# A change to a kernel

A Trainium2 kernel in raw Bass. Each change is traced through the code before it is run; then its result is given, and at the end why.

## The inputs

From the reference program:

~~~python
D_MODEL = 1024
BATCH = 1
SEQ = 1024
DEPTH = 1
SB_HEADS = 8
SB_HEAD_DIM = 64
SB_WIDTH = SB_HEADS * SB_HEAD_DIM
MLA_HEADS = 4
MLA_NOPE_DIM = 128
MLA_ROPE_DIM = 64
MLA_QK_DIM = MLA_NOPE_DIM + MLA_ROPE_DIM
MLA_V_DIM = 128
MLA_Q_RANK = 384
MLA_KV_RANK = 256
MLA_WIDTH = MLA_HEADS * MLA_V_DIM
MIX_WIDTH = SB_WIDTH + MLA_WIDTH
IN_PROJ_WIDTH = 3 * SB_WIDTH + MLA_Q_RANK + MLA_KV_RANK + MLA_ROPE_DIM
D_FF = -(-8 * D_MODEL // (3 * 256)) * 256
N_MOD = 6
BLOCK_Q = 128
ROPE_THETA = 10000.0
EPS = 1e-6
kernel_name = "hymba_sb_mla_adaln_layer"
_drawn_inputs = setup_inputs
def setup_inputs(seed: int = 0) -> dict:
    key = jax.random.key(seed)
    ks = jax.random.split(key, 24)
    f32 = jnp.float32
    def w(k, shape, fan_in):
        return jax.random.normal(k, shape, f32) * (fan_in ** -0.5)
    def gain(k, n):
        return 1.0 + 0.01 * jax.random.normal(k, (DEPTH, n), f32)
    x = jax.random.normal(ks[0], (BATCH, SEQ, D_MODEL), f32)
    c = jax.random.normal(ks[1], (BATCH, D_MODEL), f32)
    offsets = jax.random.randint(ks[2], (BATCH, 1), 0, 512, dtype=jnp.int32)
    positions = offsets + jnp.arange(SEQ, dtype=jnp.int32)[None, :]
    return {
        "x": x,
        "c": c,
        "positions": positions,
        "w_ada": w(ks[3], (DEPTH, D_MODEL, N_MOD * D_MODEL), D_MODEL) * 0.5,
        "b_ada": 0.01 * jax.random.normal(ks[4], (DEPTH, N_MOD * D_MODEL), f32),
        "norm_attn": gain(ks[5], D_MODEL),
        "norm_ffn": gain(ks[6], D_MODEL),
        "w_in": w(ks[7], (DEPTH, D_MODEL, IN_PROJ_WIDTH), D_MODEL),
        "q_a_norm": gain(ks[8], MLA_Q_RANK),
        "w_q_up": w(ks[9], (DEPTH, MLA_Q_RANK, MLA_HEADS * MLA_QK_DIM), MLA_Q_RANK),
        "kv_a_norm": gain(ks[10], MLA_KV_RANK),
        "w_kv_up": w(ks[11], (DEPTH, MLA_KV_RANK, MLA_HEADS * (MLA_NOPE_DIM + MLA_V_DIM)), MLA_KV_RANK),
        "q_norm": gain(ks[12], MLA_QK_DIM),
        "k_nope_norm": gain(ks[13], MLA_NOPE_DIM),
        "k_rope_norm": gain(ks[14], MLA_ROPE_DIM),
        "out_norm_sb": gain(ks[15], SB_WIDTH),
        "out_norm_mla": gain(ks[16], MLA_WIDTH),
        "w_out": w(ks[17], (DEPTH, MIX_WIDTH, D_MODEL), MIX_WIDTH),
        "w_gate": w(ks[18], (DEPTH, D_MODEL, D_FF), D_MODEL),
        "w_up": w(ks[19], (DEPTH, D_MODEL, D_FF), D_MODEL),
        "w_down": w(ks[20], (DEPTH, D_FF, D_MODEL), D_FF),
    }
def setup_inputs(seed=0):
    import zlib
    import numpy as np
    out = dict(_drawn_inputs(seed))
    spreads = {}
    factors = {'b_ada': 3.931,
     'norm_attn': 8.0,
     'norm_ffn': 8.0,
     'q_a_norm': 8.0,
     'kv_a_norm': 8.0,
     'q_norm': 8.0,
     'k_nope_norm': 8.0,
     'k_rope_norm': 8.0,
     'out_norm_sb': 8.0,
     'out_norm_mla': 8.0}
    for name, (base, spread) in spreads.items():
        noise = np.random.default_rng([zlib.crc32(name.encode()), seed]).standard_normal(out[name].shape)
        drawn = base * np.exp(spread * noise) if base else spread * noise
        out[name] = __import__('jax').numpy.asarray(drawn.astype(out[name].dtype))
    for name, factor in factors.items():
        out[name] = (out[name] * factor).astype(out[name].dtype)
    return out
~~~

## The kernel

This version passes the check below. Parts that the changes do not touch are left out, as marked.

~~~python
import numpy as np
from contextlib import ExitStack
import concourse.bass as bass
from concourse import mybir
F32 = mybir.dt.float32
F32R = mybir.dt.float32r
BF16 = mybir.dt.bfloat16
I32 = mybir.dt.int32
ALU = mybir.AluOpType
ACT = mybir.ActivationFunctionType
AX = mybir.AxisListType
P = 128
S = 1024
# ... lines 14 to 16 left out
SBH, SBD = 8, 64
MH, NOPE, ROPE, VD = 4, 128, 64, 128
QK = NOPE + ROPE
# ... lines 20 to 25 left out
PRIME = 2
# ... lines 27 to 31 left out
N_IN = len(W_COLS)
N_UP = 5
N_OUT = KD
H_OUT = N_IN
H_GU = H_OUT + N_OUT
# ... lines 37 to 41 left out
        self.eng, self.sem, self.base, self.n, self.at = eng, sem, 0, 0, 0
# ... lines 43 to 50 left out
        self.at = self.base + i * per
    def end(self, times, per):
        assert self.n == per, (self.n, per)
        self.base, self.n = self.base + times * per, 0
        self.at = self.base
ORDER0 = [7, 1, 5, 3, 2, 4, 0, 6]
UNITS = [(e, i) for e in range(2) for i in ORDER0]
NU = len(UNITS)
LAG = 3
BLOCKS = [NT - i for _, i in UNITS]
# ... lines 61 to 67 stand in the diff
    base = 16512
    def at(name, shape, dt, kb):
        return nc.alloc_sbuf_tensor_at(name, shape, dt, offset=base + int(kb * 1024))
    ident = at("ident", [P, P], F32, 0)
    identb = at("identb", [P, P], BF16, 0.5)
    mask_sb = at("mask_sb", [P, P], BF16, 0.75)
    mask_mla = at("mask_mla", [P, P], BF16, 1.0)
    ones = at("ones", [P, P], F32, 1.5)
# ... lines 76 to 105 left out
    qkT = at("qkT", [P, 8, S], F32, 34)
# ... lines 107 to 120 left out
    UQH = at("UQH", [P, 3, MH * QK], F32R, 106)
    UQL = at("UQL", [P, 3, MH * QK], F32R, 115)
    UKH = at("UKH", [P, 2, D], F32R, 124)
# ... lines 124 to 135 left out
    VS = at("VS", [P, NT, SBH * SBD], F32, 82)
    pm = [at(f"pm{s}", [P, S], F32, 10 + 4 * s) for s in range(2)]
    pmT = [at(f"pmT{s}", [P, S], F32, 18 + 4 * s) for s in range(2)]
    KRH = [at("KRH0", [P, S], F32R, 26), at("KRH1", [P, S], F32R, 98)]
    KRL = [at("KRL0", [P, S], F32R, 30), at("KRL1", [P, S], F32R, 102)]
    mqH = [at(f"mqH{e}", [P, S], F32R, 106 + 16 * e) for e in range(2)]
    mqL = [at(f"mqL{e}", [P, S], F32R, 110 + 16 * e) for e in range(2)]
    mkH = [at(f"mkH{e}", [P, S], F32R, 114 + 16 * e) for e in range(2)]
    mkL = [at(f"mkL{e}", [P, S], F32R, 118 + 16 * e) for e in range(2)]
# ... lines 145 to 154 stand in the diff
    wT = [at(f"wT{s}", [P, S], F32, 167 + 4 * s) for s in range(2)]
    grow = at("grow", [P, 2, 512], F32, 176)
    o_sb = at("o_sb", [P, SBH * NT, SBD], F32, 190)
    mixH = at("mixH", [P, KD, S], F32R, 82)
    mixL = at("mixL", [P, KD, S], F32R, 114)
    junk = at("junk", [P, 512], F32, 98)
    ostage = [at(f"ostage{s}", [P, 2, 512], F32, 148 + 4 * s) for s in range(2)]
    x2 = at("x2", [P, KD, S], F32, 34)
# ... lines 163 to 174 left out
    ps = ctx.enter_context(nc.psum_tensor("ps", [P, 8, 512], F32))
    def pair(b, n=S):
        return ps[:, b:b + 2, :].rearrange("p b n -> p (b n)")[:, 0:n]
    names = """small_in pool_const trig_args trig_done silu_c_done x_sq x_add x_turned stat_ms stat_r stat_diag stat_bc acc1_done mod1_mm a1_done
        xr_done h_done hH_done hL_done split_h split_l pe_tile in_evac ada2_in ada_acc mod2_mm mod2_sum low_sq low_add low_mm low_done
        dve lh_done ll_done q_mm kv_mm q_sq k_sq q_ms q_r k_ms q_free kr_free rk_done kv_free k_scaled work_done tr_done
        t_act t_dve vt_mm vt_even vt_odd low_over kr_zero left_one kr_h kr_l
        m_h m_l m_qk m_max m_nm m_exp m_tr m_ta m_tv m_av m_o
        sk_zero s_h s_l s_qk s_nb s_b s_scan s_wd s_tr s_ta s_av s_o
        grow_in o_sq o_ms o_r o_scaled o_mm mix_h mix_l x2_in sqa_zero sqa_done x2_done x2_half half_mm x2_sq x2_spill r2_mm xn2_done h2H_done
        h2L_done silu_done t_done th_done tl_done d_mm xres_in y_done y_out""".split()
# ... lines 186 to 191 stand in the diff
        return n + 1 + PRIME
    def one(ap):
        return ap.rearrange("p o n -> p (o n)")
    def stick_heads(tt):
        return o_sb[:].rearrange("p (h v) n -> p h v n", v=NT)[:, :, ORDER0.index(tt), :]
    def by_heads(ap):
        return ap.rearrange("p (h n) -> p h n", n=SBD)
    def stick_out(i, v):
        if i == SBH // 2 - 1 and v >= NU - OUT_GROUP:
            return 6 + (v + 1) % 2, 0
        return 6 + v // OUT_GROUP % 2, v % OUT_GROUP * SBD
    def stick_copies(tt):
        v = NT + ORDER0.index(tt)
        whole = (SBH // 2 - 1) * NU // OUT_GROUP
# ... lines 206 to 225 left out
    def _(sp):
        def load_raw(r, par, i, src):
            if not (isinstance(r, int) and r < 2):
                sp.wait_ge(sem["split_h"], r - 1)
                sp.wait_ge(sem["split_l"], r - 1)
            sp.dma_start(raw[par % 2][:, 0:src.shape[-1]], src).then_inc(raw_in[par % 2], 16)
        sp.dma_start(cols[:], cols_d).then_inc(sem["small_in"], 16)
        sp.dma_start(rows[:], rows_d).then_inc(sem["small_in"], 16)
        sp.dma_start(pos_i[:], pos_d).then_inc(sem["small_in"], 16)
        for k in range(4):
            sp.dma_start(x_in[:, 2 * k:2 * k + 2, :], xT[2 * k:2 * k + 2].rearrange("j p n -> p j n")).then_inc(xin_in[k], 16)
        for j in range(2):
            load_raw(j, j, 0, win_d[j])
        for g in range(KD // 2):
            sp.dma_start(ada1[:, g], ada1_d[g]).then_inc(ada1_in[g], 16)
        step = 0
        for t0, n in SEGMENTS[:-1]:
            def body(i, t0=t0, step=step):
                for u in range(2):
                    load_raw(t0 + 2 + 2 * i + u, t0 + u, i, one(win_d[bass.ds(t0 + 2 + 2 * i + u, 1)].rearrange("o p n -> p o n")))
                sp.wait_ge(sem["ada_acc"], step + i + 1)
                sp.dma_start(ada2[:], one(ada2_d[bass.ds(step + i, 1)].rearrange("o p n -> p o n"))).then_inc(sem["ada2_in"], 16)
            repeat(sp, n, body)
            step += n
        for k in range(3):
# ... lines 251 to 263 stand in the diff
                load_raw(r + 2 * i, r, i, one(wout_d[bass.ds(2 + u + 2 * i, 1)].rearrange("o p n -> p o n")))
        for u in range(2):
            r = raw_index(H_GU) + u
            load_raw(r, r, 0, gu_d[u])
        sp.wait_ge(sem["x2_half"], 4)
        sp.dma_start(x2_d.rearrange("j p n -> p j n"), x2[:]).then_inc(sem["x2_spill"], 16)
        with sp.Fori(0, NF - 1) as i:
            for u in range(2):
                r = raw_index(H_GU) + 2 + u
                load_raw(r + 2 * i, r, i, one(gu_d[bass.ds(2 + u + 2 * i, 1)].rearrange("o p n -> p o n")))
        for hf in range(2):
            with sp.Fori(0, NF // 2) as i:
# ... lines 276 to 279 left out
    def _(pool):
        for n in ("q_r", "rk_done"):
            pool.sem_inc(sem[n], PRIME)
# ... lines 283 to 303 left out
        for j in range(KD):
            pool.wait_ge(sem["hH_done"], j + 1)
            nc.gpsimd.tensor_tensor(hL[:, j, :], x_in[:, j, :], hH[:, j, :], ALU.subtract).then_inc(sem["hL_done"], 1)
# ... lines 307 to 320 left out
                pool.wait_ge(sem["k_ms"], tt + 1)
                nc.gpsimd.tensor_tensor(rstd[:, u, 4:9], qms[:, u, 4:9], nhalf[:, 0:5], ALU.pow).then_inc(sem["rk_done"], 1)
        repeat(pool, NT // 2, head_rsqrt)
        pool.wait_ge(sem["low_over"], 1)
        for e in range(2):
            o = 64 * (1 - e)
            pool.memset(KRH[e][o:o + 64, :].bitcast(F32), 0.0).then_inc(sem["kr_zero"], 1)
            pool.memset(KRL[e][o:o + 64, :].bitcast(F32), 0.0).then_inc(sem["kr_zero"], 1)
# ... lines 329 to 337 stand in the diff
        for tt in range(NT):
            pool.wait_ge(sem["o_ms"], tt + 1)
            nc.gpsimd.tensor_tensor(ors[:, ORDER0[tt], :], oms[:, ORDER0[tt], :], nhalf[:, 0:2], ALU.pow).then_inc(sem["o_r"], 1)
        pool.wait_ge(sem["mix_l"], NT)
        pool.memset(sqa[:], 0.0).then_inc(sem["sqa_zero"], 1)
        for hf in range(2):
            rsqrt(3 + hf, 3, 4 * hf, 4 * hf + 4)
        for hf in range(2):
# ... lines 346 to 356 left out
    def _(act):
        for n in ("in_evac", "lh_done", "q_sq", "k_sq", "kv_free", "k_scaled", "t_act", "m_exp", "m_ta", "s_nb", "s_b", "s_ta", "silu_done"):
            act.sem_inc(sem[n], PRIME)
        A = nc.scalar.activation
        def split(h, par, i):
            r = raw_index(par)
            act.wait_ge(raw_in[r % 2], 16 * (r // 2 + 1) + 16 * i)
            act.wait_ge(sem["pe_tile"], after(h - 2))
            A(WH[par % 2][:], raw[r % 2][:], ACT.Copy).then_inc(sem["split_h"], 1)
        act.wait_ge(sem["small_in"], 48)
        A(silu_c[:], cols[:, C_C:C_C + KD], ACT.Silu).then_inc(sem["silu_c_done"], 1)
        for j in range(KD):
# ... lines 369 to 371 left out
            A(sq[j % 2][:] if j else sqs[:], x_in[:, j, :], ACT.Square).then_inc(sem["x_sq"], 1)
        split(0, 0, 0)
        split(1, 1, 0)
        act.wait_ge(sem["trig_args"], 1)
        A(trig[:], ang[:], ACT.Sin).then_inc(sem["trig_done"], 1)
        for j in range(KD):
            act.wait_ge(sem["xr_done"], j + 1)
            act.wait_ge(sem["a1_done"], j // 2 + 1)
            A(x_in[:, j, :], x_in[:, j, :], ACT.Identity, scale=a1[:, j:j + 1], bias=mod1[:, j:j + 1]).then_inc(sem["h_done"], 1)
            act.wait_ge(sem["h_done"], j + 1)
            A(hH[:, j, :], x_in[:, j, :], ACT.Copy).then_inc(sem["hH_done"], 1)
        def in_tile(t, par, i, dst, last=False):
            if not last:
                split(t + 1, par + 1, i)
            act.wait_ge(sem["pe_tile"], after(t))
            A(dst, pair(2 * (par % 2)), ACT.Copy).then_inc(sem["in_evac"], 1)
        def in_pair(t0, i):
            for u in range(2):
                t = t0 + 2 * i + u
                dst = one(lowT[:, bass.ds(t, 1), :]) if t0 < 6 else qkT[:, t - 6, :]
                in_tile(t, t0 + u, i, dst)
        split(2, 2, 0)
# ... lines 394 to 397 left out
        def low_square(k):
            if k >= 3:
                act.wait_ge(sem["low_add"], k - 2)
            A(sql[k if k < 3 else k - 2][:], lowT[:, k, :], ACT.Square).then_inc(sem["low_sq"], 1)
# ... lines 402 to 408 left out
        split(15, 15, 0)
        act.wait_ge(sem["low_done"], 5)
        in_tile(14, 14, 0, vT[:, 0, :], last=True)
        split(16, 16, 0)
        in_tile(15, 15, 0, vT[:, 1, :], last=True)
        split(17, 17, 0)
        def up_split(k):
            r = N_IN + k
            act.wait_ge(raw_in[r % 2], 16 * (r // 2 + 1))
            dst, src = (UQH[:, k, :], raw[r % 2][:, 0:MH * QK]) if k < 3 else (UKH[:, k - 3, :], raw[r % 2][:])
            A(dst, src, ACT.Copy).then_inc(sem["split_h"], 1)
# ... lines 420 to 428 left out
        def low_split(tt, s):
            act.wait_ge(sem["kv_mm"], after(tt - 2))
            A(LH[s][:], lowT[:, 0:5, bass.ds(tt * P, P)], ACT.Copy).then_inc(sem["lh_done"], 1)
        def turn_out(tt):
            act.wait_ge(sem["tr_done"], after(tt))
            A(QN[:, :, bass.ds(tt * P, P)], ps[:, 4, :].rearrange("p (h n) -> p h n", h=MH), ACT.Copy).then_inc(sem["t_act"], 1)
            A(QRK[:, :, bass.ds(tt * P, P)], ps[:, 6, 0:3 * P].rearrange("p (h n) -> p h n", h=3), ACT.Copy).then_inc(sem["t_act"], 1)
        def up_tile(tt, s, first=False, last=False):
            act.wait_ge(sem["q_mm"], after(tt))
            act.wait_ge(sem["tr_done"], after(tt - 2))
            A(work[s][:, 0:MH * QK].rearrange("p (b n) -> p b n", b=2), ps[:, 0:2, 0:384], ACT.Square).then_inc(sem["q_sq"], 1)
# ... lines 440 to 444 left out
            A(ksq[:, 0:512].rearrange("p (h n) -> p h n", h=MH), kv[:, :, 0, :], ACT.Square).then_inc(sem["k_sq"], 1)
            A(ksq[:, 512:576], ps[:, 7, 64:128], ACT.Square).then_inc(sem["k_sq"], 1)
            A(work[s][:, 768:896], kv[:, 0, 0, :], ACT.Copy).then_inc(sem["kv_free"], 1)
            A(work[s][:, 1024:1408].rearrange("p (h n) -> p h n", h=3), kv[:, 1:MH, 0, :], ACT.Copy).then_inc(sem["kv_free"], 1)
            A(one3(VM[:, bass.ds(tt, 1), :]), kv[:, :, 1, :], ACT.Copy).then_inc(sem["kv_free"], 1)
# ... lines 450 to 452 left out
            act.wait_ge(sem["kv_free"], 3 * tt + 3 + PRIME)
            for h in range(MH):
                o = 768 if h == 0 else 896 + 128 * h
                A(work[s][:, o:o + P], work[s][:, o:o + P], ACT.Copy, scale=rstd[:, s, 4 + h:5 + h]).then_inc(sem["k_scaled"], 1)
# ... lines 457 to 467 left out
        def values_out(tt):
            act.wait_ge(sem["vt_mm"], tt + 1)
            A(VS[:, tt, :], ps[:, tt, :], ACT.Copy).then_inc(sem["vt_even"], 1)
        def mla_split(p, e, t=slice(0, S)):
            if p or e:
                act.wait_ge(sem["m_qk"], PRIME if p == 0 else after(NU * (p - 1) + (7 if e == 0 else NU - 1)))
            if e == 0:
                A(mrH[p][:, t], QRK[:, p, t], ACT.Copy).then_inc(sem["m_h"], 1)
            A(mqH[e][:, t], QN[:, 2 * p + e, t], ACT.Copy).then_inc(sem["m_h"], 1)
            A(mkH[e][:, t], KN[:, 2 * p + e, t], ACT.Copy).then_inc(sem["m_h"], 1)
# ... lines 478 to 480 left out
        act.wait_ge(sem["t_act"], 2 * (NT - 1) + PRIME)
        act.wait_ge(sem["t_dve"], after(NT - 2))
        mla_split(0, 0, slice(0, S - P))
        turn_out(NT - 1)
        act.wait_ge(sem["t_act"], 2 * NT + PRIME)
        act.wait_ge(sem["t_dve"], after(NT - 1))
        act.sem_inc(sem["low_over"], 1)
        mla_split(0, 0, slice(S - P, S))
        for e in range(2):
            o = 64 * e
            A(KRH[e][o:o + 64, :], QRK[o:o + 64, 2, :], ACT.Copy).then_inc(sem["kr_h"], 1)
            values_out(4 + 2 * e)
        def mla_copy(u, v):
            act.wait_ge(sem["m_tr"], after(u))
            act.wait_ge(sem["m_av"], after(u - 2))
            n = G0[v] * P
            A(pmT[v % 2][:, 0:n], ps[:, 4, 0:n], ACT.Copy).then_inc(sem["m_ta"], 1)
        def stick_copy(u, v):
            act.wait_ge(sem["s_tr"], after(u))
# ... lines 500 to 512 stand in the diff
                    u, n = p * NU + v, BLOCKS[v] * P
                    act.wait_ge(sem["m_nm"], after(u))
                    act.wait_ge(sem["m_tr"], after(u - 2))
                    A(pm[v % 2][:, 0:n], pair(2 * (v % 2), n), ACT.Exp, bias=nmx[:, v:v + 1], scale=QK ** -0.5,
                      accum_out=den[:, v:v + 1]).then_inc(sem["m_exp"], 1)
                if v >= 2:
                    mla_copy(p * NU + v - 2, v - 2)
                if v == SPLIT1:
                    mla_split(p, 1)
                if v == SPLIT0:
# ... lines 523 to 538 stand in the diff
                    mla_squares(v)
                if last and v >= NU - 1:
                    tt = v - (NU - 1)
                    act.wait_ge(sem["s_o"], stick_copies(ORDER0[tt]) + PRIME)
                    act.wait_ge(sem["o_sq"], NT + tt)
                    stick_squares(ORDER0[tt])
                if v < NU:
                    u, n = i * NU + v, BLOCKS[v] * P
                    act.wait_ge(sem["s_qk"], after(u))
                    act.wait_ge(sem["s_scan"], after(u - 2))
                    A(omb[v % 2][:, 0:n], pair(2 * (v % 2), n), ACT.Sigmoid, scale=-(SBD ** -0.5)).then_inc(sem["s_nb"], 1)
                if v >= 2:
                    stick_copy(i * NU + v - 2, v - 2)
# ... lines 552 to 563 stand in the diff
            act.wait_ge(sem["s_o"], stick_copies(ORDER0[tt]) + PRIME)
            act.wait_ge(sem["o_sq"], NT + tt)
            stick_squares(ORDER0[tt])
        for tt in range(NT):
            if tt == 0:
                act.wait_ge(sem["o_sq"], 2 * NT)
            act.wait_ge(sem["o_mm"], tt + 1)
            A(mixH[:, :, tt * P:(tt + 1) * P], mix_banks(tt), ACT.Copy).then_inc(sem["mix_h"], 1)
        def out_tile(t, par, i):
            if par:
                split(H_OUT + t + 1, H_OUT + par + 1, i)
            act.wait_ge(sem["x2_done"], after(t))
            A(sq2[par % 2][:], one(x2[:, bass.ds(t, 1), :]), ACT.Square).then_inc(sem["x2_sq"], 1)
# ... lines 577 to 583 left out
        split(H_OUT + N_OUT - 1, H_OUT + N_OUT - 1, 0)
        def half_square(k):
            hf, u = k // 2, k % 2
            act.wait_ge(sem["x2_half"], k + 1)
            A(sq2[u][:, 512 * hf:512 * hf + 512], x2[:, KD - 2 + u, 512 * hf:512 * hf + 512], ACT.Square).then_inc(sem["x2_sq"], 1)
        for k in range(3):
            half_square(k)
        split(H_GU, H_GU, 0)
        for n in range(2 * KD):
            if n == 3:
                half_square(3)
                split(H_GU + 1, H_GU + 1, 0)
            hf, j = n // KD, n % KD
            act.wait_ge(sem["xn2_done"], n + 1)
            A(h2H[:, j, 512 * hf:512 * hf + 512], xn2[j % 2][:], ACT.Identity, bias=mod2[:, 8 + j:9 + j]).then_inc(sem["h2H_done"], 1)
        def gate(f, f0, i):
            if f0:
                split(H_GU + 2 * f + 1, H_GU + 2 * f0 + 1, 2 * i)
            else:
                split(H_GU + 2, H_GU + 2, 0)
            act.wait_ge(sem["pe_tile"], after(H_GU + 2 * f))
            act.wait_ge(sem["t_done"], after(f - 2))
            A(gs[f0 % 2][:], pair(4 * (f0 % 2)), ACT.Silu).then_inc(sem["silu_done"], 1)
            if f0:
                split(H_GU + 2 * f + 2, H_GU + 2 * f0 + 2, 2 * i)
        ffn_tiles(act, gate)
        def t_split(d, f, hf, s):
            act.wait_ge(sem["pe_tile"], after(H_DN + d - 2))
            A(TH[s][:], one(t_all[:, bass.ds(f, 1), 512 * hf:512 * hf + 512]), ACT.Copy).then_inc(sem["th_done"], 1)
        def down(d0, i, splits=2):
            for u in range(2):
                d, f = d0 + 2 * i + u, d0 % NF + 2 * i + u
                t_split(d, f, d0 // NF, u)
                if u < splits:
                    split(H_DN + d + 1, H_DN + d0 + u + 1, i)
# ... lines 619 to 623 left out
    def _(dve):
        for n in ("q_free", "kr_free", "work_done", "t_dve", "m_max", "m_nm", "m_tv", "m_o", "s_scan", "s_wd", "s_o", "t_done", "ll_done", "x2_done", "sqa_done"):
            dve.sem_inc(sem[n], PRIME)
        V = nc.vector
# ... lines 628 to 642 left out
        ch(V.tensor_scalar(turns[:], turns[:], magic, None, ALU.subtract))
# ... lines 644 to 658 left out
        def wsplit(h, par):
            r = raw_index(par)
            dve.wait_ge(sem["split_h"], h + (r - par) + 1)
            V.tensor_tensor(WL[par % 2][:], raw[r % 2][:], WH[par % 2][:], ALU.subtract).then_inc(sem["split_l"], 1)
# ... lines 663 to 683 left out
        wsplit(0, 0)
        wsplit(1, 1)
# ... lines 686 to 691 left out
        def scale_shift(g):
            dve.wait_ge(sem["mod1_mm"], g + 1)
            j = slice(2 * g, 2 * g + 2)
# ... lines 695 to 706 left out
        def in_pair(t0, i, step=None):
            for u in range(2):
                wsplit(t0 + 2 * i + u + 1, t0 + u + 1)
# ... lines 710 to 715 left out
        wsplit(2, 2)
# ... lines 717 to 737 left out
        def up_split(k):
            r = N_IN + k
            dve.wait_ge(sem["split_h"], r + 1)
            if k < 3:
                V.tensor_tensor(UQL[:, k, :], raw[r % 2][:, 0:MH * QK], UQH[:, k, :], ALU.subtract).then_inc(sem["split_l"], 1)
            else:
                V.tensor_tensor(UKL[:, k - 3, :], raw[r % 2][:], UKH[:, k - 3, :], ALU.subtract).then_inc(sem["split_l"], 1)
        for g in range(4):
            mod2_sum(g)
        wsplit(17, 17)
# ... lines 748 to 757 left out
        def low_split(tt, s):
            dve.wait_ge(sem["lh_done"], after(tt))
            V.tensor_tensor(LL[s][:], lowT[:, 0:5, bass.ds(tt * P, P)], LH[s][:], ALU.subtract).then_inc(sem["ll_done"], 1)
# ... lines 761 to 763 left out
        def up_tile(tt, s, first=False, last=False):
# ... lines 765 to 776 left out
            dve.wait_ge(sem["k_sq"], 2 * tt + 2 + PRIME)
# ... lines 778 to 787 left out
            dve.wait_ge(sem["q_free"], 4 * tt + 4 + PRIME)
            x = w[:, 0:5 * QK].rearrange("p (h n) -> p h n", h=5)[:, :, NOPE:QK].rearrange("p h (c n) -> p h c n", c=2)
            for c, dst in ((0, rope_c), (1, rope_s)):
                for hv in range(2):
                    tab = one(trig[:, bass.ds(tt, 1), c, :]).unsqueeze(1).broadcast_to([P, 5, HALF])
                    ch(V.tensor_tensor(dst[:, :, hv, :], x[:, :, hv, :], tab, ALU.mult))
            ch.sync()
            ch(V.tensor_tensor(rot[s][:, 0:5, 0:HALF], rope_c[:, :, 0, :], rope_s[:, :, 1, :], ALU.subtract))
# ... lines 796 to 814 left out
        def mla_split(p, e, t=slice(0, S), done=3):
# ... lines 816 to 818 left out
            for k, (lo, x, hi) in enumerate(ops):
                dve.wait_ge(sem["m_h"], done + 5 * p + 3 * e + k + 1)
                V.tensor_tensor(lo[:, t], x, hi[:, t], ALU.subtract).then_inc(sem["m_l"], 1)
        values_out(1)
        values_out(3)
        mla_split(0, 0, slice(0, S - P), 0)
        turn_out(NT - 1)
        mla_split(0, 0, slice(S - P, S))
        dve.wait_ge(sem["low_over"], 1)
        for e in range(2):
            o = 64 * e
            dve.wait_ge(sem["kr_h"], e + 1)
            V.tensor_tensor(KRL[e][o:o + 64, :], QRK[o:o + 64, 2, :], KRH[e][o:o + 64, :], ALU.subtract).then_inc(sem["kr_l"], 1)
            values_out(5 + 2 * e)
        def mla_copy(i, v):
            if BLOCKS[v] > 1:
                dve.wait_ge(sem["m_tr"], after(i * NU + v))
                dve.wait_ge(sem["m_av"], after(i * NU + v - 2))
# ... lines 837 to 848 stand in the diff
            for v in range(NU + 3):
                if v < NU:
                    u, n = p * NU + v, BLOCKS[v] * P
                    dve.wait_ge(sem["m_qk"], after(u))
                    V.reduce_max(mx[:, v:v + 1], pair(2 * (v % 2), n), axis=AX.X).then_inc(sem["m_max"], 1)
                    dve.wait_ge(sem["m_max"], maxima(p, v + 1, max(0, v - 3)))
                    V.tensor_scalar(nmx[:, v:v + 1], mx[:, v:v + 1], -(QK ** -0.5), None, ALU.mult).then_inc(sem["m_nm"], 1)
                if 2 <= v < NU + 2:
# ... lines 857 to 860 left out
                    dve.wait_ge(sem["m_av"], after(p * NU + k))
                    V.reciprocal(rden[:, k:k + 1], den[:, k:k + 1]).then_inc(sem["m_max"], 1)
                    dve.wait_ge(sem["m_max"], maxima(p, v + 1, k + 1))
                    V.tensor_scalar(o_mla[:, qt, (2 * p + e) * VD:(2 * p + e + 1) * VD], ps[:, 6 + k % 2, 0:VD], rden[:, k:k + 1], None, ALU.mult).then_inc(sem["m_o"], 1)
                if v == SPLIT1:
                    mla_split(p, 1)
                if v == SPLIT0:
                    if p == 0:
# ... lines 869 to 875 stand in the diff
                if v < NU:
                    u, n = i * NU + v, BLOCKS[v] * P
                    dve.wait_ge(sem["s_nb"], after(u))
                    dve.wait_ge(sem["s_wd"], after(u - 2))
                    V.tensor_tensor_scan(left[v % 2][:, 1:n], omb[v % 2][:, 0:n - 1], omb[v % 2][:, 0:n - 1], 1.0, ALU.mult, ALU.bypass).then_inc(sem["s_scan"], 1)
                if v < NU:
                    dve.wait_ge(sem["s_b"], after(u))
                    dve.wait_ge(sem["s_scan"], after(u))
                    V.tensor_tensor(beta[v % 2][:, 0:n], beta[v % 2][:, 0:n], left[v % 2][:, 0:n], ALU.mult).then_inc(sem["s_wd"], 1)
                if v >= 3:
                    k = v - 3
                    single = last and k >= NU - OUT_GROUP
                    if single or k % OUT_GROUP == OUT_GROUP - 1:
                        w = 1 if single else OUT_GROUP
# ... lines 890 to 903 stand in the diff
            dve.wait_ge(sem["o_sq"], NT + tt + 1)
            V.tensor_scalar(oms[:, ORDER0[tt], :], oss[:, ORDER0[tt], :], 1.0 / 512, EPS, ALU.mult, ALU.add).then_inc(sem["o_ms"], 1)
        for i in range(SBH // 2):
            stick(i, last=(i == SBH // 2 - 1))
        dve.wait_ge(sem["grow_in"], 16)
        for tt in range(3, NT):
            head_mean_squares(tt)
        for tt in range(NT + 1):
# ... lines 912 to 917 left out
            if tt >= 1:
                k = tt - 1
                dve.wait_ge(sem["mix_h"], k + 1)
                V.tensor_tensor(mixL[:, :, k * P:(k + 1) * P], mix_banks(k), mixH[:, :, k * P:(k + 1) * P], ALU.subtract).then_inc(sem["mix_l"], 1)
        dve.wait_ge(sem["x2_in"], 16)
        dve.wait_ge(sem["sqa_zero"], 1)
        def out_tile(t, par, b):
            if par:
                wsplit(H_OUT + t + 1, H_OUT + par + 1)
            dve.wait_ge(sem["pe_tile"], after(H_OUT + t))
            xt = one(x2[:, bass.ds(t, 1), :])
# ... lines 929 to 938 left out
        wsplit(H_OUT + N_OUT - 1, H_OUT + N_OUT - 1)
        def half_residual(k):
# ... lines 941 to 943 left out
            else:
                dve.wait_ge(sem["pe_tile"], after(H_OUT + N_OUT - 2 + u))
            t = slice(512 * hf, 512 * hf + 512)
            xt = x2[:, KD - 2 + u, t]
            V.scalar_tensor_tensor(xt, ps[:, 2 * u + hf, :], mod2[:, KD - 2 + u:KD - 1 + u], xt, ALU.mult, ALU.add).then_inc(sem["x2_half"], 1)
        def half_add(k):
            t = slice(512 * (k // 2), 512 * (k // 2) + 512)
# ... lines 951 to 953 left out
        def modulate_half(n):
            if n < 2 * KD:
# ... lines 956 to 960 left out
                V.scalar_tensor_tensor(xn2[j % 2][:], x2[:, j, 512 * hf:512 * hf + 512], a2[:, j:j + 1], ps[:, 6 + hf, :], ALU.mult, ALU.mult).then_inc(sem["xn2_done"], 1)
            if n >= 1:
                hf, j = (n - 1) // KD, (n - 1) % KD
                t = slice(512 * hf, 512 * hf + 512)
                dve.wait_ge(sem["h2H_done"], n)
                V.scalar_tensor_tensor(h2L[:, j, t], xn2[j % 2][:], mod2[:, 8 + j:9 + j], h2H[:, j, t], ALU.add, ALU.subtract).then_inc(sem["h2L_done"], 1)
        def half_means(hf):
            dve.wait_ge(sem["r2_mm"], hf + 1)
            t = slice(4 * hf, 4 * hf + 4)
# ... lines 970 to 980 left out
        wsplit(H_GU, H_GU)
        for n in range(2 * KD + 1):
# ... lines 983 to 985 left out
            if n == 4:
                wsplit(H_GU + 1, H_GU + 1)
# ... lines 988 to 993 left out
        def t_split(d, f, hf, s):
            dve.wait_ge(sem["th_done"], d + 1)
            V.tensor_tensor(TL[s][:], one(t_all[:, bass.ds(f, 1), 512 * hf:512 * hf + 512]), TH[s][:], ALU.subtract).then_inc(sem["tl_done"], 1)
        def gate(f, f0, i):
            if f0:
                wsplit(H_GU + 2 * f + 1, H_GU + 2 * f0 + 1)
            wsplit(H_GU + 2 * f + 2, H_GU + 2 * f0 + 2)
# ... lines 1001 to 1006 left out
        def down(d0, i, ahead=0, splits=2):
            for u in range(2):
                d, f = d0 + 2 * i + u, d0 % NF + 2 * i + u
                if u >= ahead:
                    t_split(d, f, d0 // NF, u)
                if u < splits:
                    wsplit(H_DN + d + 1, H_DN + d0 + u + 1)
# ... lines 1014 to 1019 left out
        for hf in range(2):
            if hf == 0:
                down(0, 0, ahead=1)
            else:
                wsplit(H_DN + NF + 2, H_DN + NF + 2)
# ... lines 1025 to 1031 left out
            for o in range(KD):
                if hf == 0 and o == 4:
                    down(NF, 0, ahead=1, splits=1)
                result(hf, o)
    @block.tensor
    def _(pe):
        for n in ("pe_tile", "q_mm", "kv_mm", "tr_done", "m_qk", "m_tr", "m_av", "s_qk", "s_tr", "s_av"):
            pe.sem_inc(sem[n], PRIME)
        mm = nc.tensor.matmul
        def three(out, lh, ll, rh, rl, first, last):
            mm(out, lh, rh, start=first, stop=False)
            mm(out, lh, rl, start=False, stop=False)
            return mm(out, ll, rh, start=False, stop=last)
        def proj_tile(h, par, b, XH, XL):
            pe.wait_ge(sem["split_l"], h + (raw_index(par) - par) + 1)
            s = par % 2
            for j in range(KD):
                for k, (l, r) in enumerate(((WH, XH), (WH, XL), (WL, XH))):
                    for hf in range(2):
                        last = mm(ps[:, b + hf, :], l[s][:, j * P:(j + 1) * P], r[:, j, 512 * hf:512 * hf + 512],
                                  start=(j == 0 and k == 0), stop=(j == KD - 1 and k == 2))
            last.then_inc(sem["pe_tile"], 1)
        def half_chunk(s, b, hf, j, XH, XL):
            w, t = slice(j * P, (j + 1) * P), slice(512 * hf, 512 * hf + 512)
            return three(ps[:, b + hf, :], WH[s][:, w], WL[s][:, w], XH[:, j, t], XL[:, j, t], j == 0, j == KD - 1)
        def broadcast(k, diag, b, halves=(0, 1)):
            pe.wait_ge(sem["stat_diag"], k + 1)
            for hf in halves:
                ins = mm(ps[:, b + hf, :], ones[:], diag[:, 4 * hf:4 * hf + 4, :].rearrange("p t n -> p (t n)"), start=True, stop=True)
# ... lines 1061 to 1066 left out
        def adaln1(g):
# ... lines 1068 to 1074 left out
            for m in range(4):
                w = slice(m * P, (m + 1) * P)
                mm(ps[:, 4 + g % 2, m:m + 1], ada1[:, g, KD - 1, w], silu_c[:, KD - 1:KD], start=True, stop=False, skip_group_check=True)
                last = mm(ps[:, 4 + g % 2, m:m + 1], acc1[g % 2][:, w], ones[:, 0:1], start=False, stop=True, skip_group_check=True)
# ... lines 1079 to 1128 left out
        def turn(tt, s):
            pe.wait_ge(sem["work_done"], after(tt))
            pe.wait_ge(sem["k_scaled"], 4 * tt + 4 + PRIME)
            pe.wait_ge(sem["t_act"], 2 * tt + PRIME)
# ... lines 1133 to 1141 left out
        def up_tile(tt, s, first=False):
            pe.wait_ge(sem["ll_done"], after(tt))
            pe.wait_ge(sem["q_free"], 4 * tt + PRIME)
            for k in range(3):
                for c in range(2):
                    last = three(ps[:, c, 0:384], LH[s][:, k, :], LL[s][:, k, :], UQH[:, k, 384 * c:384 * (c + 1)], UQL[:, k, 384 * c:384 * (c + 1)], k == 0, k == 2)
            last.then_inc(sem["q_mm"], 1)
            pe.wait_ge(sem["kv_free"], 3 * tt + PRIME)
            for k in range(2):
                for c in range(2):
                    last = three(ps[:, 2 + c, :], LH[s][:, 3 + k, :], LL[s][:, 3 + k, :], UKH[:, k, 512 * c:512 * (c + 1)], UKL[:, k, 512 * c:512 * (c + 1)], k == 0, k == 1)
# ... lines 1153 to 1164 left out
        pe.wait_ge(sem["q_free"], 4 * NT + PRIME)
        values_turn(0)
        values_turn(1)
        pe.wait_ge(sem["kv_free"], 3 * NT + PRIME)
# ... lines 1169 to 1171 left out
        pe.wait_ge(sem["t_act"], 2 * NT + PRIME)
        pe.wait_ge(sem["t_dve"], after(NT - 1))
        for tt in range(4, NT):
            values_turn(tt)
        sfree = {"m": "m_exp", "s": "s_b"}
        def mla_scores(p, e, q0, out, k0, w, diagonal):
            q, k = slice(q0, q0 + P), slice(k0, k0 + w)
            three(out, mqH[e][:, q], mqL[e][:, q], mkH[e][:, k], mkL[e][:, k], True, False)
            last = three(out, mrH[p][:, q], mrL[p][:, q], KRH[e][:, k], KRL[e][:, k], False, not diagonal)
            if diagonal:
                last = mm(out[:, 0:P], identb[:], mask_mla[:], start=False, stop=True)
# ... lines 1183 to 1189 stand in the diff
        def qk(pre, i, v, scores):
            (e, qt), n = UNITS[v], BLOCKS[v] * P
            for c0 in range(0, n, 512):
                w = min(512, n - c0)
                last = scores(i, e, qt * P, ps[:, 2 * (v % 2) + c0 // 512, 0:w], qt * P + c0, w, c0 == 0)
            last.then_inc(sem[pre + "_qk"], 1)
        def mla_turn(i, v):
            u, b = i * NU + v, BLOCKS[v]
            pe.wait_ge(sem["m_exp"], after(u))
            pe.wait_ge(sem["m_ta"], after(u - 1))
            pe.wait_ge(sem["m_tv"], i * NG1 + G1_BEFORE[v] + PRIME)
# ... lines 1201 to 1204 left out
        def mla_values(i, v):
# ... lines 1206 to 1209 left out
            if b > 1:
                pe.wait_ge(sem["m_tv"], i * NG1 + G1_BEFORE[v + 1] + PRIME)
            for k in range(b):
                last = mm(ps[:, 6 + v % 2, 0:VD], pmT[v % 2][:, k * P:(k + 1) * P],
                          VM[:, qt + k, (2 * i + e) * VD:(2 * i + e + 1) * VD], start=(k == 0), stop=(k == b - 1))
            last.then_inc(sem["m_av"], 1)
        def stick_turn(i, v):
# ... lines 1217 to 1222 left out
        def stick_values(i, v):
            u, b = i * NU + v, BLOCKS[v]
            e, qt = UNITS[v]
            bank, c = stick_out(i, v)
            if v % OUT_GROUP == 0:
                pe.wait_ge(sem["s_o"], after(u // OUT_GROUP - 2))
            elif c == 0:
                pe.wait_ge(sem["s_o"], after(u // OUT_GROUP - 2 + v % OUT_GROUP))
            pe.wait_ge(sem["s_ta"], after(u))
            for k in range(b):
# ... lines 1233 to 1243 stand in the diff
                    pe.wait_ge(sem[sfree[pre]], after(i * NU + v))
                    ahead(v)
                turn_unit(i, v)
                if v >= 1:
                    values(i, v - 1)
            values(i, NU - 1)
        pe.wait_ge(sem["vt_even"], 2)
        pe.wait_ge(sem["vt_odd"], 2)
        pe.wait_ge(sem["kr_zero"], 2)
        pe.wait_ge(sem["kr_l"], 1)
        pe.wait_ge(sem["m_l"], 6)
        for v in range(2):
            qk("m", 0, v, mla_scores)
        def mla_ahead(v):
            pe.wait_ge(sem["m_l"], 11)
# ... lines 1259 to 1279 stand in the diff
                pe.wait_ge(sem["mix_l"], tt - 1)
            for c in range(8):
                last = nc.tensor.transpose(ps[:, 2 * (tt % 2) + c // 4, c % 4 * P:(c % 4 + 1) * P], ostage[tt % 2][:, c // 4, c % 4 * P:(c % 4 + 1) * P], ident[:])
            last.then_inc(sem["o_mm"], 1)
        for tt in range(NT // 2 + 1):
            mix(tt)
        mix_at = {(0, 4): 5, (1, 0): 6, (1, 4): 7}
        pe.wait_ge(sem["split_l"], raw_index(H_OUT) + 2)
# ... lines 1288 to 1296 left out
        def out_pair(i):
            for u in range(2):
                t = 2 + 2 * i + u
                pe.wait_ge(sem["x2_done"], after(t - 2))
                proj_tile(H_OUT + t, H_OUT + 2 + u, 2 * u, mixH, mixL)
# ... lines 1302 to 1307 left out
        for hf in range(2):
            for u in range(2):
                if hf == 0:
                    pe.wait_ge(sem["split_l"], raw_index(H_OUT) + N_OUT - 1 + u)
# ... lines 1312 to 1348 left out
        def down_tile(hf, d, par, first=False, last_=False):
# ... lines 1350 to 1352 left out
            for o in range(KD):
# ... lines 1354 to 1357 left out
                w = slice(o * P, (o + 1) * P)
                last = three(ps[:, o, :], WH[s][:, w], WL[s][:, w], TH[s][:], TL[s][:], first, last_)
# ... lines 1360 to 1372 left out
    ctx.close()
def kernel(**inputs):
# ... lines 1375 to 1381 left out
    arrays = {
        "xT": c(g["x"][0, ::-1].T.reshape(KD, P, S)),
# ... lines 1384 to 1402 left out
    build(nc, aps["xT"], aps["cols"], aps["rows"], aps["grow"], aps["pos"], aps["ada1"], aps["ada2"], aps["win"], aps["qup"],
# ... lines 1404 to 1406 left out
~~~

## The check

Each version is built for the chip and then run in the instruction-level simulator with its race detector on. The run must end, and the outputs must be finite and agree with the reference within bounds. A version can fail by a data race, a semaphore race, a deadlock, NaN or inf, wrong values, a read of memory that it has not written, or a refusal by the build. The simulator fills memory that was never written with NaN and refuses most reads of bytes that still belong to an earlier tile. The race detector takes semaphore waits and drains, with what follows from them, as order. Queue order serves between TensorE's matmuls and transposes, except in the row-tile case below; on another engine it does not order a compute instruction's write after an earlier compute instruction's read, whatever the distance. It also counts as data races, when nothing orders them, two engines on one PSUM bank and 32-partition quadrant, reads included; two matmuls from different row tiles of one tiling mode into one bank and quadrant; and two Pool instructions in which different Q7 cores both read or both write the same 16 partitions, the cores being counted from each operand's start partition. A wait on an engine's compute instruction covers its earlier compute instructions. Most reads of SBUF or PSUM bytes last written under another tensor's name are refused, padding included.

## Change 1, to the kernel above

~~~diff
--- before.py
+++ after.py
@@ -61,7 +61,9 @@
 G0 = [(b + 1) // 2 for b in BLOCKS]
 G1_BEFORE = [sum(b > 1 for b in BLOCKS[:k]) for k in range(NU + 1)]
 NG1 = G1_BEFORE[NU]
-SPLIT1, SPLITQ, SPLIT0 = 2, 6, 12
+SPLIT1, SPLIT0 = 2, 12
+SB_Q, SB_K, SB_OUT = 4, 6, 11
+HEAD_DMAS = 5
 OUT_GROUP = 4
 def build(nc, xT, cols_d, rows_d, grow_d, pos_d, ada1_d, ada2_d, win_d, qup_d, kvup_d, wout_d, gu_d, down_d, x2_d, out_d):
     ctx = ExitStack()
@@ -145,10 +147,13 @@
     mrH = [at("mrH0", [P, S], F32R, 138), at("mrH1", [P, S], F32R, 142)]
     mrL = [at("mrL0", [P, S], F32R, 202), at("mrL1", [P, S], F32R, 158)]
     o_mla = at("o_mla", [P, NT, MH * VD], F32, 66)
-    skH = [at(f"skH{e}", [P, S], F32R, 106 + 16 * e) for e in range(2)]
-    skL = [at(f"skL{e}", [P, S], F32R, 110 + 16 * e) for e in range(2)]
-    sqH = [at(f"sqH{e}", [P, S], F32R, 114 + 16 * e) for e in range(2)]
-    sqL = [at(f"sqL{e}", [P, S], F32R, 118 + 16 * e) for e in range(2)]
+    pairQH = at("pairQH", [P, S], F32R, 106)
+    pairQL = at("pairQL", [P, S], F32R, 110)
+    pairKH = at("pairKH", [P, S], F32R, 114)
+    pairKL = at("pairKL", [P, S], F32R, 118)
+    headQ = [at("headQ0", [P, S], F32R, 26), at("headQ1", [P, S], F32R, 122)]
+    headKH = [at("headKH0", [P, S], F32R, 30), at("headKH1", [P, S], F32R, 126)]
+    headKL = [at("headKL0", [P, S], F32R, 138), at("headKL1", [P, S], F32R, 130)]
     beta = [at(f"beta{s}", [P, S], F32, 142 + 4 * s) for s in range(2)]
     omb = [at(f"omb{s}", [P, S], F32, 150 + 4 * s) for s in range(2)]
     left = [at(f"left{s}", [P, S + 8], F32, 158 + 4.5 * s) for s in range(2)]
@@ -186,6 +191,7 @@
     sem = {n: ctx.enter_context(nc.semaphore(n)) for n in names}
     ada1_in = [ctx.enter_context(nc.semaphore(f"ada1_in{k}")) for k in range(KD // 2)]
     xin_in = [ctx.enter_context(nc.semaphore(f"xin_in{k}")) for k in range(4)]
+    head_in = [ctx.enter_context(nc.semaphore(f"head_in{e}")) for e in range(2)]
     raw_in = [ctx.enter_context(nc.semaphore(f"raw_in{k}")) for k in range(2)]
     block = ctx.enter_context(nc.Block())
     def after(n):
@@ -251,13 +257,26 @@
             load_raw(N_IN + k, N_IN + k, 0, qup_d[k])
         for k in range(2):
             load_raw(N_IN + 3 + k, N_IN + 3 + k, 0, kvup_d[k])
+        def stack_head(p, e):
+            own, other = slice(64 * e, 64 * e + 64), slice(64 - 64 * e, 128 - 64 * e)
+            sp.wait_ge(sem["s_h"], 2 * p + 2)
+            sp.wait_ge(sem["s_l"], 2 * p + 2)
+            for dst, src in ((headQ[e][own, :], pairQH[own, :]), (headQ[e][other, :], pairQL[own, :]), (headKH[e][own, :], pairKH[own, :]),
+                             (headKH[e][other, :], pairKH[own, :]), (headKL[e][own, :], pairKL[own, :])):
+                sp.dma_start(dst.bitcast(F32), src.bitcast(F32)).then_inc(head_in[e], 16)
+        stack_head(0, 0)
+        sp.wait_ge(sem["m_qk"], after(2 * NU - 1))
+        stack_head(0, 1)
         sp.wait_ge(sem["m_av"], after(2 * NU - 1))
         sp.dma_start(grow[:], grow_d).then_inc(sem["grow_in"], 16)
+        for p in range(1, SBH // 2):
+            for e in range(2):
+                sp.wait_ge(sem["s_qk"], after((p - 1) * NU + 8 * e + 7))
+                stack_head(p, e)
+        sp.dma_start(x2[:], xT.rearrange("j p n -> p j n")).then_inc(sem["x2_in"], 16)
+        sp.wait_ge(sem["s_qk"], after((SBH // 2 - 1) * NU + 7))
         for u in range(2):
             load_raw(raw_index(H_OUT) + u, raw_index(H_OUT) + u, 0, wout_d[u])
-        sp.wait_ge(sem["s_h"], 3 * SBH // 2)
-        sp.wait_ge(sem["s_l"], 3 * SBH // 2)
-        sp.dma_start(x2[:], xT.rearrange("j p n -> p j n")).then_inc(sem["x2_in"], 16)
         with sp.Fori(0, N_OUT // 2 - 1) as i:
             for u in range(2):
                 r = raw_index(H_OUT) + 2 + u
@@ -329,9 +348,8 @@
         for e, u in ((0, NU + 7), (1, 2 * NU - 1)):
             pool.wait_ge(sem["m_qk"], after(u))
             o = 64 * (1 - e)
-            pool.memset(skH[e][o:o + 64, :].bitcast(F32), 0.0).then_inc(sem["sk_zero"], 1)
-            pool.memset(skL[e][o:o + 64, :].bitcast(F32), 0.0).then_inc(sem["sk_zero"], 1)
-            pool.wait_ge(sem["sk_zero"], 2 * e + 2)
+            pool.memset(headKL[e][o:o + 64, :].bitcast(F32), 0.0).then_inc(sem["sk_zero"], 1)
+            pool.wait_ge(sem["sk_zero"], e + 1)
         for s in range(2):
             pool.memset(left[s][:, 0:1], 1.0).then_inc(sem["left_one"], 1)
         pool.wait_ge(sem["left_one"], 2)
@@ -500,13 +518,14 @@
             act.wait_ge(sem["s_av"], after(u - 2))
             n = BLOCKS[v] * P
             A(wT[v % 2][:, 0:n], pair(4, n), ACT.Copy).then_inc(sem["s_ta"], 1)
-        def stick_q(p, wait):
-            act.wait_ge(*wait)
-            A(sqH[p % 2][:], qkT[:, p, :], ACT.Copy).then_inc(sem["s_h"], 1)
-        def stick_k(p, e, wait):
-            act.wait_ge(*wait)
-            o = 64 * e
-            A(skH[e][o:o + 64, :], qkT[o:o + 64, 4 + p, :], ACT.Copy).then_inc(sem["s_h"], 1)
+        def stick_q(p):
+            if p == 0:
+                act.wait_ge(sem["m_qk"], after(NU + 7))
+            for e in range(2):
+                act.wait_ge(head_in[e], 16 * HEAD_DMAS * p)
+            A(pairQH[:], qkT[:, p, :], ACT.Copy).then_inc(sem["s_h"], 1)
+        def stick_k(p):
+            A(pairKH[:], qkT[:, 4 + p, :], ACT.Copy).then_inc(sem["s_h"], 1)
         for p in range(MH // 2):
             for v in range(NU + 2):
                 if v < NU:
@@ -523,16 +542,16 @@
                     if p == 0:
                         mla_split(1, 0)
                     else:
-                        stick_q(0, (sem["m_qk"], after(NU + 7)))
-                        stick_k(0, 0, (sem["m_qk"], after(NU + 7)))
+                        stick_q(0)
+                        stick_k(0)
         def mla_squares(tt):
             A(junk[:], o_mla[:, tt, :], ACT.Square, accum_out=oss[:, tt, 1:2]).then_inc(sem["o_sq"], 1)
         def stick_squares(tt):
             A(by_heads(junk[:]), stick_heads(tt), ACT.Square, accum_out=oss[:, tt, 0:1]).then_inc(sem["o_sq"], 1)
         def stick(i, last=False):
             for v in range(NU + 2):
-                if last and v < 2:
-                    split(H_OUT + v, H_OUT + v, 0)
+                if last and SB_OUT <= v < SB_OUT + 2:
+                    split(H_OUT + v - SB_OUT, H_OUT + v - SB_OUT, 0)
                 if last and v < NT:
                     if v:
                         act.wait_ge(sem["o_sq"], v)
@@ -552,12 +571,10 @@
                 if v < NU:
                     act.wait_ge(sem["s_tr"], after(u - 2))
                     A(beta[v % 2][:, 0:n], pair(2 * (v % 2), n), ACT.Sigmoid, scale=SBD ** -0.5).then_inc(sem["s_b"], 1)
-                if v == SPLIT1:
-                    stick_k(i, 1, (sem["s_qk"], i * NU + PRIME))
-                if v == SPLITQ and not last:
-                    stick_q(i + 1, (sem["s_qk"], i * NU + PRIME))
-                if v == SPLIT0 and not last:
-                    stick_k(i + 1, 0, (sem["s_qk"], after(i * NU + 7)))
+                if v == SB_Q and not last:
+                    stick_q(i + 1)
+                if v == SB_K and not last:
+                    stick_k(i + 1)
         for i in range(SBH // 2):
             stick(i, last=(i == SBH // 2 - 1))
         for tt in range(3, NT):
@@ -837,12 +854,11 @@
                 n0, n = G0[v] * P, BLOCKS[v] * P
                 V.tensor_copy(pmT[v % 2][:, n0:n], ps[:, 5, 0:n - n0]).then_inc(sem["m_tv"], 1)
         def stick_q(p):
-            dve.wait_ge(sem["s_h"], 3 * p + 1)
-            V.tensor_tensor(sqL[p % 2][:], qkT[:, p, :], sqH[p % 2][:], ALU.subtract).then_inc(sem["s_l"], 1)
-        def stick_k(p, e):
-            o = 64 * e
-            dve.wait_ge(sem["s_h"], 3 * p + 2 + e)
-            V.tensor_tensor(skL[e][o:o + 64, :], qkT[o:o + 64, 4 + p, :], skH[e][o:o + 64, :], ALU.subtract).then_inc(sem["s_l"], 1)
+            dve.wait_ge(sem["s_h"], 2 * p + 1)
+            V.tensor_tensor(pairQL[:], qkT[:, p, :], pairQH[:], ALU.subtract).then_inc(sem["s_l"], 1)
+        def stick_k(p):
+            dve.wait_ge(sem["s_h"], 2 * p + 2)
+            V.tensor_tensor(pairKL[:], qkT[:, 4 + p, :], pairKH[:], ALU.subtract).then_inc(sem["s_l"], 1)
         def maxima(p, done, recips):
             return 2 * NU * p + min(done, NU) + recips + PRIME
         for p in range(MH // 2):
@@ -869,7 +885,7 @@
                         mla_split(1, 0)
                     else:
                         stick_q(0)
-                        stick_k(0, 0)
+                        stick_k(0)
         dve.wait_ge(sem["left_one"], 2)
         def stick(i, last=False):
             for v in range(NU + 3):
@@ -890,14 +906,12 @@
                         bank, c = stick_out(i, k)
                         dve.wait_ge(sem["s_av"], after(i * NU + k))
                         V.tensor_copy(o_sb[:, i * NU + k + 1 - w:i * NU + k + 1, :], by_heads(ps[:, bank, c + SBD - w * SBD:c + SBD])).then_inc(sem["s_o"], 1)
-                if v == SPLIT1:
-                    stick_k(i, 1)
-                if v == SPLITQ and not last:
+                if v == SB_Q and not last:
                     stick_q(i + 1)
-                if v == SPLIT0 and not last:
-                    stick_k(i + 1, 0)
-                if last and v < 2:
-                    wsplit(H_OUT + v, H_OUT + v)
+                if v == SB_K and not last:
+                    stick_k(i + 1)
+                if last and SB_OUT <= v < SB_OUT + 2:
+                    wsplit(H_OUT + v - SB_OUT, H_OUT + v - SB_OUT)
                 if last and v >= NU:
                     head_mean_squares(v - NU)
         def head_mean_squares(tt):
@@ -1183,7 +1197,8 @@
             return last
         def stick_scores(p, e, q0, out, k0, w, diagonal):
             q, k = slice(q0, q0 + P), slice(k0, k0 + w)
-            last = three(out, sqH[p % 2][:, q], sqL[p % 2][:, q], skH[e][:, k], skL[e][:, k], True, not diagonal)
+            mm(out, headQ[e][:, q], headKH[e][:, k], start=True, stop=False)
+            last = mm(out, headQ[e][:, q], headKL[e][:, k], start=False, stop=not diagonal)
             if diagonal:
                 last = mm(out[:, 0:P], identb[:], mask_sb[:], start=False, stop=True)
             return last
@@ -1233,11 +1248,11 @@
                 last = mm(ps[:, bank, c:c + SBD], wT[v % 2][:, k * P:(k + 1) * P],
                           VS[:, qt + k, (2 * i + e) * SBD:(2 * i + e + 1) * SBD], start=(k == 0), stop=(k == b - 1))
             last.then_inc(sem["s_av"], 1)
-        def attention(pre, i, scores, turn_unit, values, split_done, ahead):
+        def attention(pre, i, scores, turn_unit, values, second_head, ahead):
             for v in range(NU):
                 if v + 2 < NU:
                     if v + 2 == NU // 2:
-                        pe.wait_ge(sem[pre + "_l"], split_done)
+                        pe.wait_ge(*second_head)
                     pe.wait_ge(sem[sfree[pre]], after(i * NU + v))
                     qk(pre, i, v + 2, scores)
                 elif ahead:
@@ -1259,21 +1274,21 @@
             qk("m", 1, v + 2 - NU, mla_scores)
         def stick_ahead(i):
             def first(v):
-                pe.wait_ge(sem["s_l"], 3 * i + 2)
+                pe.wait_ge(head_in[0], 16 * HEAD_DMAS * (i + 1))
                 qk("s", i, v + 2 - NU, stick_scores)
             return first
         def stick_first(v):
-            pe.wait_ge(sem["sk_zero"], 2)
+            pe.wait_ge(sem["sk_zero"], 1)
             stick_ahead(0)(v)
         pe.wait_ge(sem["kr_zero"], 4)
         pe.wait_ge(sem["kr_l"], 2)
         pe.wait_ge(sem["vt_even"], NT // 2)
         pe.wait_ge(sem["vt_odd"], NT // 2)
-        attention("m", 0, mla_scores, mla_turn, mla_values, 8, mla_ahead)
-        attention("m", 1, mla_scores, mla_turn, mla_values, 13, stick_first)
-        pe.wait_ge(sem["sk_zero"], 4)
+        attention("m", 0, mla_scores, mla_turn, mla_values, (sem["m_l"], 8), mla_ahead)
+        attention("m", 1, mla_scores, mla_turn, mla_values, (sem["m_l"], 13), stick_first)
+        pe.wait_ge(sem["sk_zero"], 2)
         for i in range(SBH // 2):
-            attention("s", i, stick_scores, stick_turn, stick_values, 3 * i + 3, stick_ahead(i + 1) if i + 1 < SBH // 2 else None)
+            attention("s", i, stick_scores, stick_turn, stick_values, (head_in[1], 16 * HEAD_DMAS * (i + 1)), stick_ahead(i + 1) if i + 1 < SBH // 2 else None)
         def mix(tt):
             pe.wait_ge(sem["o_scaled"], 2 * tt + 2)
             if tt >= 2:
~~~

### Trace

1. The diff, hunk by hunk.
 - Constants: SPLITQ goes; SB_Q=4, SB_K=6, SB_OUT=11, HEAD_DMAS=5 arrive.
 - Buffers: pairQH/QL/KH/KL at 106/110/114/118; headQ at 26/122, headKH at 30/126, headKL at 138/130; skH, skL, sqH, sqL go.
 - Two semaphores, `head_in[e]`.
 - SP: `stack_head` copies, the x2 load moved ahead of the first wout loads, and those loads now held by an `s_qk` wait.
 - Pool: one memset per head into headKL; sk_zero counts 1 and 2.
 - ACT and DVE: `stick_q`/`stick_k` work on the whole pair, twice per p; the first two wout splits move to v=11, 12.
 - PE: `stick_scores` is two matmuls; waits move from s_l to head_in.

2. Arithmetic. headQ[e] holds QH in the own 64 partitions and QL in the other 64. headKH[e] holds KH in both halves, so the first matmul gives QH·KH + QL·KH. headKL[e] holds KL in its own half and zero in the other, so the second gives QH·KL. These are the three products of the old `three(...)`, with start on the first and `stop=not diagonal` on the second. Own slices: e=0 is 0:64 and 64:128; e=1 is 64:128 and 0:64. The memset offset `o = 64 * (1 - e)` is the other half. The values agree.

3. Operand legality. Both matmuls take 128 partitions starting at 0, F32R on both sides, width at most 512. The copies use SBUF slices at partition 0 or 64, bitcast to F32 on both ends, so there is no cast and HWDGE is allowed (the Trainium skill's DMA page ties only casts and accumulates to GpSimd). 64 partitions by 4 KiB stays far below the descriptor limit. Every byte of headQ, headKH and headKL is written under its own name.

4. First writes over MLA buffers. Does pairQH at 106 land on live mqH0? mqH0, mqL0, mkH0, mkL0 are read by e=0 units, last in unit NU+7 for p=1. ACT's `stick_q(0)` waits `m_qk, after(NU + 7)` before writing; `stick_k(0)` follows on ACT. DVE writes pairQL and pairKL after s_h 1 and 2, which carry that wait. Closed.
 headQ0 and headKH0 cover KRH0 and KRL0 (26 to 34), also read last by e=0 scores. `stack_head(0, 0)` waits `s_h` 2 and `s_l` 2, hence m_qk after(NU+7). headKL0 covers mrH0, whose last score is p=0, unit NU-1; the memset waits after(NU+7) as well. headQ1, headKH1, headKL1 cover mqH1, mqL1, mkH1, live to unit 2NU-1; the memset and `stack_head(0, 1)` both wait `after(2*NU-1)`. Closed.

5. Pair buffers reused. At i=0, v=4, ACT runs `stick_q(1)` and waits head_in[0] and head_in[1] at 80, that is, all five copies of both heads of pair 0. Those copies came after s_l 2, so DVE's reads of pairQH and pairKH are also over. `stick_k(1)` at v=6 comes later on ACT behind the same wait. DVE overwrites pairQL after s_h 3 and pairKL after s_h 4, and these carry it too. Middle trip p=2 waits 160; last p=3 waits 240 at i=2. Closed.

6. Head buffers reused. `stack_head(p, e)` follows `s_qk after((p-1)*NU + 8*e + 7)`: for p=1, units 7 and 15; for p=3, units 39 and 47. UNITS puts e=0 in v 0..7 and e=1 in 8..15, so these are the last readers. The memset halves of headKL are never overwritten by the copies. On the reading side PE waits head_in[0] at 80(i+1) in `first`, and head_in[1] at 80(i+1) when v+2 == 8, before unit 8. sk_zero 1 precedes the first e=0 score; sk_zero 2 precedes `attention("s", 0)`, hence the first e=1 score. Closed.

7. Can the shared head_in count be met by different copies? The skill warns against two in-flight DMAs on one semaphore when an intermediate count is awaited. Here each wait asks for a whole batch. Batch p of either head starts only after s_h 2p+2, which ACT raises after its waits at 80p. PE's wait on head_in[0] for pair p precedes unit pNU+7, which the next batch awaits; the one on head_in[1] precedes unit pNU+15. So no increment of a later batch can reach an earlier wait. s_h and s_l each have one engine as producer. No semaphore race appears.

8. Deadlock, p=0. ACT makes pair 0 at MLA p=1, v=12, DVE likewise; PE first needs head_in[0]=80 in `stick_first` at v=14, after all MLA scores are issued (the last at loop v=13). ACT by v=12 needs only PE turns to about unit 10. `stack_head(0, 1)` needs m_qk of unit 2NU-1, which does not depend on any head_in copy. SP then waits m_av of 2NU-1; PE reaches it with head_in[0] alone.
 Later pairs: pair 1 is made at i=0, v=4 and 6, where head_in[1]=80 needs nothing beyond MLA. PE needs head_in[0]=160 at loop v=14 of i=0, while SP needs unit 7. At i=1 loop v=6 PE needs head_in[1]=160, while SP needs unit 15, done at i=0 loop v=13. Last: ACT at i=2, v=4 waits 240 on head_in[1], which follows unit 31, behind it. No cycle.

9. x2 at 34 to 66 covers qkT exactly. Is its load too early? It follows `stack_head(3, 1)`, so s_h ≥ 8 and s_l ≥ 8, the full totals of 2 per pair. ACT's and DVE's last qkT reads are over. Closed.

10. wout loads. The allocations of raw, WH and WL are in left-out lines, so whether they meet 26 to 34 cannot be formed. Suppose they do: raw is loaded after `s_qk after(3*NU + 7)`, the last score of e=0 and so the last reader of headQ0, headKH0 and headKL0. ACT's split waits raw_in and DVE's wsplit waits split_h, so all three inherit the order. If they lay on 106 to 138 or on 142 and up, they would meet old or still live stick buffers, which the passing code filled at the same stage.
 Liveness: ACT at v=11 waits raw_in, which needs unit 3NU+7, issued by PE at loop v=5 after s_b of v=5. DVE's wsplit at the end of v=11 follows ACT's split at the head of v=11; ACT up to there needs scans of v=8 or so and turns of older units, so DVE does not block it. Splits still run in order H_OUT, H_OUT+1, before `H_OUT + 2`. Closed.

11. Pool: memset of headKL0 on 64:128, then `sk_zero` 1 awaited, headKL1 on 0:64, `sk_zero` 2 awaited, then left. No pair of Pool instructions is unordered there.

12. Tail. mixH covers pairQH and pairQL; mixL covers pairKH, pairKL, headQ1, headKH1, headKL1 and headKL0. Mix writes follow o_mm from PE, which comes after PE's waits head_in = 320 and after all stick matmuls, so neither copies nor scores remain. KRH1 at 98, junk and beta keep their bytes and times.

13. Weighing: no fault found. The riskiest new access is ACT's rewrite of pairQH while SP copies may still read it; `act.wait_ge(head_in[e], 16 * HEAD_DMAS * p)` closes it. The remaining doubt lies in the left-out allocations. The forecast is a pass.

Verdict before the run: it passes the check (chance of passing: 86 in 100).

### Result

The version passed the check. It also gave the right result on a Trainium2 chip.

## Why change 1 passed

A near version failed with a data race:

~~~text
RaceCondition: Serialization hazard (Pool instruction with Q7 core 0 writing SBUF partitions 64-79 then Pool instruction with Q7 core 4 writing SBUF partitions 64-79): the earlier instruction is Pool instruction #51 and engine Pool is only synchronized with Pool instructions through #50 when the current instruction issues; two Q7 cores both reading, or both writing, the same 16 SBUF partitions at the same time can corrupt data and hang the Pool engine (seen on trn2 hardware). Make the Pool engine wait for the earlier instruction's completion before it issues the current one.
Earlier instruction:
[cut]
~~~

From that version to this one:

~~~diff
--- before.py
+++ after.py
@@ -350,4 +350,5 @@
             o = 64 * (1 - e)
             pool.memset(headKL[e][o:o + 64, :].bitcast(F32), 0.0).then_inc(sem["sk_zero"], 1)
+            pool.wait_ge(sem["sk_zero"], e + 1)
         for s in range(2):
             pool.memset(left[s][:, 0:1], 1.0).then_inc(sem["left_one"], 1)
~~~

The easiest place to break was the Pool block. `pool.memset(headKL[e][o:o + 64, :].bitcast(F32), 0.0)` with e=0 starts at partition 64. Counted from that start, Q7 core 0 writes 64-79. The later `pool.memset(left[s][:, 0:1], 1.0)` covers 128 partitions from 0, so core 4 writes 64-79. The headKL1 memset between them uses partitions 0-63 and does not touch that group.

The rule is the checker's, stated under "The check" and in the message: two Q7 cores both writing the same 16 partitions need a completion wait or an explicit drain between. The Trainium skill's GPSIMD page agrees that consecutive Pool instructions are not a barrier between cores. The changed loop keeps `pool.wait_ge(sem["sk_zero"], e + 1)`, so the first memset has finished before Pool goes on.

The near version lacks only that line. Its message names core 0, then core 4, on 64-79, with Pool synchronized only through #50. Pool instruction #51 is likely the headKL0 memset and the later one likely the first `left` memset; the printed part of the message names no tensor. The `m_qk` wait before the second trip does not cover `sk_zero`. The kernel before the change was protected by `pool.wait_ge(sem["sk_zero"], 2 * e + 2)`. The shown version also ran correctly on the chip.

The trace in hindsight. The forecast was right. Step 11 touches the deciding place and cites the `sk_zero` wait, but gives no Q7 core map, so why the wait matters is missing. Its words "No pair of Pool instructions is unordered there" are false: the two `left` memsets have no wait between them. They are harmless for this rule, since both start at partition 0 and each core writes its own 16 partitions.

The recounts in steps 4 to 9 (80 per batch, units 7, 15, 39 and 47, totals of 8) hold. Step 10 rested on the left-out allocations of raw, WH and WL; its branch about 106 to 138 was a guess. The pass settles that doubt for the simulated run, and the chip result is correct too.

To carry over. When a Pool memset at start partition 64 is followed by one over 128 partitions, count the Q7 cores from each operand's start and find the completion wait or explicit drain between the two, even where the tensors differ.
